# A change to a kernel

A Trainium2 kernel in raw Bass. Each change is traced through the code before it is run; then its result is given, and at the end why.

## The inputs

From the reference program:

~~~python
D_MODEL = 1024
BATCH = 1
SEQ = 512
DEPTH = 1
DEC_BATCH = 8
DEC_SEQ = 4
PAST_LEN = 4096
PAGE_SIZE = 128
N_BRANCH = 4
BRANCH_W = D_MODEL // N_BRANCH
GDN_H = 4
GDN_DK = 64
GDN_DV = BRANCH_W // GDN_H
HG_H = 4
HG_DK = 64
HG_DV = BRANCH_W // HG_H
SSD_H = 8
SSD_P = BRANCH_W // SSD_H
SSD_N = 64
SSD_G = 2
ML_H = 4
ML_DK = 64
ML_DV = BRANCH_W // ML_H
CONV_K = 4
CHUNK = 64
D_FF = -(-8 * D_MODEL // (3 * 256)) * 256
EPS = 1e-6
NEG = -1e30
GDN_CONV_W = 2 * GDN_H * GDN_DK + GDN_H * GDN_DV
SSD_CONV_W = SSD_H * SSD_P + 2 * SSD_G * SSD_N
IN_SPLITS = (GDN_CONV_W, GDN_H * GDN_DV, GDN_H, GDN_H,
             HG_H * HG_DK, HG_H * HG_DK, HG_H * HG_DV, HG_H * HG_DV,
             SSD_H * SSD_P, SSD_CONV_W, SSD_H,
             ML_H * ML_DK, ML_H * ML_DK, ML_H * ML_DV, ML_H * ML_DV, ML_H, ML_H,
             N_BRANCH * D_MODEL)
kernel_name = 'hybrid_gdn_hgrn2_ssd_mlstm_step'
~~~

The reference program's inputs, by name, type and shape:

~~~text
x_prompt: float32 [1, 512, 1024]
x_sample: float32 [8, 4, 1024]
c_prompt: float32 [1, 1024]
c_sample: float32 [8, 1024]
state_gdn: float32 [1, 8, 4, 64, 64]
state_gdn_conv: float32 [1, 8, 3, 768]
state_hgrn: float32 [1, 8, 4, 64, 64]
state_ssd: float32 [1, 8, 8, 64, 32]
state_ssd_conv: float32 [1, 8, 3, 512]
state_mlstm_c: float32 [1, 8, 4, 64, 64]
state_mlstm_n: float32 [1, 8, 4, 64]
state_mlstm_m: float32 [1, 8, 4]
ada_w: float32 [1, 1024, 6144]
ada_b: float32 [1, 6144]
norm1_w: float32 [1, 1024]
norm2_w: float32 [1, 1024]
w_in: float32 [1, 1024, 7960]
gdn_conv_w: float32 [1, 4, 768]
gdn_conv_b: float32 [1, 768]
gdn_a_log: float32 [1, 4]
gdn_dt_bias: float32 [1, 4]
gdn_norm_w: float32 [1, 64]
hg_lb_logits: float32 [1, 256]
hg_norm_w: float32 [1, 64]
ssd_conv_w: float32 [1, 4, 512]
ssd_conv_b: float32 [1, 512]
ssd_a_log: float32 [1, 8]
ssd_dt_bias: float32 [1, 8]
ssd_d: float32 [1, 8]
ssd_norm_w: float32 [1, 256]
ml_b_i: float32 [1, 4]
ml_b_f: float32 [1, 4]
ml_norm_w: float32 [1, 64]
w_branch: float32 [1, 4, 256, 1024]
w_out: float32 [1, 1024, 1024]
ffn_w_in: float32 [1, 1024, 5632]
ffn_w_out: float32 [1, 2816, 1024]
final_norm_w: float32 [1024]
~~~

## The kernel

This version passes the check below. Parts that the changes do not touch are left out, as marked.

~~~python
from contextlib import ExitStack
import numpy as np
import concourse.bass as bass
from concourse import mybir
F32 = mybir.dt.float32
F32R = mybir.dt.float32r
U32 = mybir.dt.uint32
ALU = mybir.AluOpType
ACT = mybir.ActivationFunctionType
AX = mybir.AxisListType
P = 128
# ... lines 12 to 18 stand in the diff
HN = TA // 2
NT = T // P
FF = 2816
KF = FF // P
DK = 64
EPS = 1e-6
BIG = 1e30
# ... lines 26 to 32 stand in the diff
BR = [GV, GV + 1, HI, HI + 1, SX, SX + 1, MV, MV + 1]
CONV_G, CONV_S = [0, 1, 2, 3, 4, 5], [18, 19, 20, 21]
R_G, R_S, R_M, NR, R_I, R_B = 4, 32, 64, 96, 96, 100
T_G, T_S, T_M, NCOL = 0, 4, 12, 16
LEVELS = [1, 2, 4, 8, 16, 32]
Y_BANK = [6, 0, 2, 6, 0]
# ... lines 39 to 45 stand in the diff
M_FFA = M_WOUT + KD
M_FFB = M_FFA + 2 * KF
# ... lines 48 to 72 left out
class Chain:
    def __init__(self, sem, stages):
        self.sem, self.stages = sem, stages
        self.at = {(t, name): n for n, (t, name, _) in enumerate(stages)}
    def begin(self, eng, t, name):
        n = self.at[(t, name)]
        if n:
            eng.wait_ge(self.sem, n)
    def after(self, eng, t, name):
        eng.wait_ge(self.sem, self.at[(t, name)] + 1)
# ... lines 83 to 145 left out
def levels_of(t):
    return range(len(LEVELS)) if t < NT else range(2)
# ... lines 148 to 160 stand in the diff
for _u, (_kind, _v) in enumerate(SEQUENCE):
    for _part in {"mix": (2, 3), "ada": (1,), "turn": (0,)}[_kind]:
        _bank = _part % 2 if _kind == "mix" else 0 if _kind == "ada" else 1
        BANK_FREE[(_u, _bank)] = _used.get(_bank, 0)
# ... lines 165 to 167 left out
ADA_READ = {v: RESULT[(u, 1)] + 1 for u, (kind, v) in enumerate(SEQUENCE) if kind == "ada"}
TILE_DONE = [RESULT[(u, 3)] + 1 for u, (kind, v) in enumerate(SEQUENCE) if kind == "mix"]
READ_OF = {g: (u, part) for (u, part), g in RESULT.items()}
def units_through(f):
    return TILE_DONE[2 * MIX_ORDER.index(f // 2) + f % 2]
NEEDS = {
# ... lines 174 to 176 left out
    ("h", PRE, "h_lb2"): [("s", PRE, "s_w")],
    ("s", PRE, "s_tail"): [("x", units_through(21))],
# ... lines 179 to 184 stand in the diff
         "h_b": 2.2, "h_g": 3.0, "h_ls": 2.6, "h_ln": 2.6, "h_silu": 3.0, "s_rb": 3.0, "g_y": 1.7, "s_w": 6.1, "s_whi": 1.1, "s_wlo": 1.3,
         "g_tail": 1.8, "g_silu": 0.8, "s_silu": 0.8,
         "g_tokens": 1.2, "g_rows": 1.6, "g_rowsc": 1.7, "g_bcast": 1.0, "g_decay": 0.66, "g_kk": 0.9, "g_first": 0.8, "g_t1": 0.65, "g_x": 1.0, "g_xc": 0.65,
         "g_sk": 1.2, "g_skc": 1.2, "g_u": 0.45, "g_out": 0.8, "g_outc00": 0.8, "g_outc10": 0.5, "g_outc01": 1.3, "g_outc11": 1.3,
# ... lines 189 to 192 left out
SAMPLE_COSTS = {"g_tokens": 0.9, "g_scale": 1.3, "g_bcast": 0.4, "g_diff": 0.7, "g_decay": 0.34, "g_kk": 0.5, "g_lower": 1.0,
                "g_first": 0.4, "g_t1": 0.3, "g_x": 0.5, "g_xc": 0.3, "g_y": 0.5, "g_upd": 0.8, "g_qk": 0.5, "g_aq": 0.3,
                "g_sk": 0.5, "g_skc": 0.25, "g_u": 2.2, "g_uc": 0.5, "g_ut": 0.4, "g_utc": 3.3, "g_out": 2.2, "g_outc": 0.6,
# ... lines 196 to 198 left out
                "s_outc": 3.0, "s_state": 2.0, "s_statec": 3.5, "m_tok": 0.9, "m_scale": 2.6, "m_bcast": 0.5, "m_diff": 0.7,
                "m_decay": 0.34, "m_qk": 0.5, "m_att": 0.6, "m_out": 4.2, "m_outc": 0.8, "m_den": 0.5, "m_denc": 4.5,
                "m_state": 2.0, "m_statec": 2.7, "m_norm": 0.4, "m_normc": 0.5}
def cost(name, engine, t=0):
    tables = (SAMPLE_COSTS, COSTS) if t == NT else (COSTS,)
    for table in tables:
        for k in range(len(name), 2, -1):
            if name[:k] in table:
                return table[name[:k]]
    return COST[engine]
def shared_order(chains):
    free = {"pe": 0.0, "dve": 0.0, "act": 0.0}
    at = {c: 0 for c in chains}
    when = {}
    ready = {c: 0.0 for c in chains}
    out, unit, part_, evac = [], 0, 0, []
    mix_tiles = [u for u, (kind, _) in enumerate(SEQUENCE) if kind == "mix"]
    split, stage_ = 1, 0
    for e in range(2):
        when[("lo", 0, e)] = 0.0
    left = {c: sum(cost(name, eng, t) + 0.1 for t, name, eng in stages) for c, stages in chains.items()}
    while unit < UNITS or any(at[c] < len(chains[c]) for c in chains):
        best = None
        for c in chains:
            if at[c] >= len(chains[c]):
                continue
            t, name, eng = chains[c][at[c]]
            needs = [when.get(("x", n[1]) if n[0] == "x" else n) for n in NEEDS.get((c, t, name), [])]
            if None in needs:
                continue
            start = max([free[eng], ready[c]] + needs)
            rank = start - WEIGHT * left[c]
            if best is None or rank < best_rank - 1e-9:
                best, best_rank = (start, c, t, name, eng), rank
        if evac:
# ... lines 234 to 245 stand in the diff
            kind, v = SEQUENCE[unit]
            bank = part_ % 2 if kind == "mix" else 0 if kind == "ada" else 1
            needs = [("x", BANK_FREE[(unit, bank)])] if BANK_FREE[(unit, bank)] else []
            if kind == "turn":
# ... lines 250 to 257 stand in the diff
        if c == "x" and name == "read":
            free[eng] = start + 0.5
            when[("x", t + 1)] = free[eng]
            evac.pop(0)
        elif c == "x" and eng != "pe":
            free[eng] = start + 0.7
            when[(name[:2], split, stage_ // 2)] = free[eng] + 0.1
            stage_ += 1
            if stage_ == 4:
                split, stage_ = split + 1, 0
        elif c == "x":
            kind, v = SEQUENCE[t]
            free[eng] = start + {"mix": 1.55, "ada": 0.9, "turn": 0.9}[kind]
            if kind == "mix" and part_ % 2:
                when[("half", v, part_ // 2)] = free[eng] + 0.1
            if (unit, part_) in RESULT:
                evac.append((free[eng] + 0.1, RESULT[(unit, part_)]))
# ... lines 275 to 277 left out
        else:
            free[eng] = start + cost(name, eng, t)
            ready[c] = free[eng] + 0.1
            when[(c, t, name)] = ready[c]
            at[c] += 1
            left[c] -= cost(name, eng, t) + 0.1
        out.append((c, t, name, eng))
# ... lines 285 to 287 left out
def trunk(nc, A, O):
    ctx = ExitStack()
    with ctx:
        ctx.enter_context(nc.allow_non_contiguous_dma(reason="state vectors, a few KB"))
        def sb(name, shape):
            return ctx.enter_context(nc.sbuf_tensor(name, shape, F32))
        def sem(name):
            return ctx.enter_context(nc.semaphore(name))
        ps = ctx.enter_context(nc.psum_tensor("ps", [P, 8, 512], F32))
# ... lines 297 to 321 left out
        twice = [("ring", [P, R, SLOT]),
                 ("hT", [P, KD, TA]),
                 ("pj", [P, 30, TA]),
                 ("scr", [P, SCR]),
                 ("high", [P, KD, TA])]
        guards = [nc.sbuf_tensor(name, shape, F32) for name, shape in twice]
        ring, hT, pj, scr, _ = (g.__enter__() for g in guards)
        for g in reversed(guards):
            g.__exit__(None, None, None)
        ring_parts, hT_parts, pj_parts, scr_parts, h_hi = (ctx.enter_context(nc.sbuf_tensor(name + "_parts", shape, F32R)) for name, shape in twice)
        x_out = nc.dram_tensor("x_scratch", [P, KD * TA], F32, kind="Internal").ap()
        def part(at, n):
            return scr[:, at:at + n]
        ada_rows = part(4744, 2048)
        cT = part(C0 - 256, KD * 32).rearrange("p (k b) -> p k b", b=32)
# ... lines 337 to 349 stand in the diff
        g_acc, g_hist, g_spad, g_tail = part(0, 1088), part(1088, 768), part(1856, 336), part(2192, 768)
        bD, bKd, bV, bQ, bDen = part(B0, 512), part(B0 + 2048, 512), part(B0 + 2560, 256), part(B0 + 2816, 512), part(B0 + 1536, 256)
        S_s1 = part(B0 + 512, P).rearrange("k (j v) -> k j v", j=4)
# ... lines 353 to 362 stand in the diff
        w_hi, w_lo = ([scr_parts[:, B0 + (2 * e + q) * PIECE:B0 + (2 * e + q + 1) * PIECE] for e in range(2)] for q in range(2))
        def mix_weights(i, e):
            n, c = load_of[("mixer", i // 2)], i % 2
            return (b[:, n % R, :].rearrange("p (k c) -> p k c", k=KD)[:, 4 * e:4 * e + 4, c * P:(c + 1) * P] for b in (ring, ring_parts))
        def mix_hi(e):
            return wx_hi[:, e, :].rearrange("p (k c) -> p k c", c=P)
        m_hi = [pj_parts[:, f, :] for f in MERGED_HI]
        m_lo = [pj_parts[:, f, :] for f in MERGED]
        f_hi = [pj_parts[:, i, :] for i in range(8)] + [h_hi[:, i, :] for i in range(8)] + [h_lo[:, i, :] for i in range(KF - 16)]
        f_lo = [pj_parts[:, 8 + i, :] for i in range(KF)]
# ... lines 373 to 375 left out
        gates = [pj[:, f, :] for f in GBUF] + [Er[:, :], Vr[:, :]]
        def piece(m):
            if m < M_GATE:
                n, e = first["z"] + m // 2, m % 2
                return n, ring[:, n % R, :].rearrange("p (k c) -> p k c", k=KD)[:, :, e * P:(e + 1) * P]
            if m < M_WOUT:
                n, e = first["gate"] + (m - M_GATE) // 2, m % 2
# ... lines 383 to 404 left out
        d_q = {n: sem(f"d_q_{n}") for n in ("gdn", "hgrn", "ssd", "mlstm")}
# ... lines 406 to 408 left out
        w_split_hi, w_split = sem("w_split_hi"), sem("w_split")
        w_done = sem("w_done")
        gate_read = sem("gate_read")
# ... lines 412 to 414 left out
        z_ready = sem("z_ready")
        q_out = {n: sem(f"q_out_{n}") for n in ("ssd", "gdn", "hgrn", "mlstm")}
# ... lines 417 to 425 left out
        x_done, x_read = sem("x_done"), sem("x_read")
# ... lines 427 to 436 left out
        gdn = Chain(gdn_s, [s for t in (PRE, *PAIRS) for s in gdn_stages(t)])
        hgrn = Chain(hgrn_s, [s for t in (PRE, *PAIRS) for s in hgrn_stages(t)])
        rest = Chain(rest_s, [s for t in (PRE, *tiles) for s in ssd_stages(t)] + [s for t in tiles for s in mlstm_stages(t)])
# ... lines 440 to 448 left out
        for kind, count in phases:
            first[kind] = n
            n += count
        counts = dict(phases)
        window, last_unit, load_of = [("ada1", n) for n in range(8)], {}, {}
        for u, (kind, v) in enumerate(SEQUENCE):
            if kind == "mix" and v % 2 == 0:
                load_of[("mixer", v // 2)] = len(window)
                window.append(("mixer", v // 2))
            if kind == "mix":
                last_unit[("mixer", v // 2)] = RESULT[(u, 3)]
            if kind == "ada":
                for e in range(2):
                    load_of[("ada2", 2 * v + e)] = len(window)
                    window.append(("ada2", 2 * v + e))
                    last_unit[("ada2", 2 * v + e)] = RESULT[(u, 1)]
        tiles_before = {"wout": 0, "ffa": 8, "ffb": 30}
        def landed(eng, slot, n):
            if isinstance(n, int):
                eng.wait_ge(w_in_slot[slot], 32 * (n // R + 1))
            else:
                eng.wait_ge(w_in_slot[slot], n * (32 // R) + (32 - slot * (32 // R)))
        block = ctx.enter_context(nc.Block())
        @block.sync
        def _(sp):
# ... lines 474 to 480 left out
            def load(kind, slot, idx):
                full = ring[:, slot, :]
                if kind in ("ada1", "ada2", "mixer", "z", "wout"):
                    src = kp({"ada1": "ada_w", "ada2": "ada_w", "mixer": "w_in", "z": "w_in", "wout": "w_out"}[kind])
                    if kind in ("mixer", "z"):
                        c0 = GROUP_COLS[(MIX_ORDER if kind == "mixer" else Z_ORDER)[idx]]
# ... lines 487 to 521 left out
            for idx in range(counts["ada1"]):
# ... lines 523 to 530 left out
            for at, name, c in ((R_G, "gdn_dt_bias", 0), (R_S, "ssd_dt_bias", 0), (R_M, "ml_b_f", 0),
                                (R_G, "gdn_a_log", 1), (R_S, "ssd_a_log", 1), (R_M, "ml_b_i", 2)):
# ... lines 533 to 539 stand in the diff
                if held == "ada1":
                    sp.wait_ge(w_used, hidx + 1)
                else:
                    sp.wait_ge(x_done, last_unit[(held, hidx)] + 1)
                load(kind, n % R, idx)
                if n == 11:
                    pre.after(sp, 0, "xc7")
                    sp.dma_start(x_out, part(0, KD * TA)).then_inc(d_xout, 16)
                    sp.dma_start(s_hist[0:3 * NB, :], A["state_ssd_conv"][0].rearrange("b k c -> (b k) c")).then_inc(d_hist, 16)
                    pre.after(sp, 0, "norm1")
                    sp.wait_ge(d_xout, 16)
                    sp.dma_start(g_hist[0:3 * NB, :], A["state_gdn_conv"][0].rearrange("b k c -> (b k) c")).then_inc(d_hist, 16)
                if n == 14:
                    for p in range(2):
                        for q in range(2):
                            at, h = slice(q * DK, (q + 1) * DK), 2 * p + q
                            for Qx, name, d in ((Q_g, "state_gdn", "gdn"), (Q_h, "state_hgrn", "hgrn")):
                                sp.dma_start(Qx[at, p], A[name][0, :, h].rearrange("b k v -> k b v")).then_inc(d_q[d], 16)
                            sp.dma_start(Q_n[at, p, :], A["state_mlstm_n"][0, :, h].rearrange("b k -> k b")).then_inc(d_q["mlstm"], 16)
# ... lines 559 to 565 stand in the diff
            stored_at = [0]
            def store(dst, src):
# ... lines 568 to 573 left out
            def qheads(dst, S, name):
                for p in range(2):
                    for q in range(2):
                        sp.dma_start(dst[:, 2 * p + q].rearrange("b k v -> k b v"), S[q * DK:(q + 1) * DK, p]).then_inc(q_out[name], 16)
            def lift_weights(d):
# ... lines 579 to 585 stand in the diff
                    store(O[5][0, 0, 4 * g + j], S_s[g * DK:(g + 1) * DK, j])
            hgrn.after(sp, NT, "h_statec")
# ... lines 588 to 590 left out
            gdn.after(sp, NT, "g_statec")
            qheads(O[10][0], Q_g, "gdn")
            heads(O[2][0, 0], S_g)
            rest.after(sp, NT, "m_normc")
            lift_weights(1)
            qheads(O[15][0], Q_c, "mlstm")
# ... lines 597 to 599 left out
                    store(O[16][0, :, 2 * p + q].rearrange("b k -> k b"), Q_n[q * DK:(q + 1) * DK, p, :])
                    store(O[8][0, 0, 2 * p + q].unsqueeze(1), S_n[q * DK:(q + 1) * DK, p, 0:1])
# ... lines 602 to 608 stand in the diff
                if idx >= 8 and idx % 2 == 0:
                    lift_weights(idx // 2 - 2)
            for idx in range(R):
                sp.wait_ge(w_split, M_GATE + 2 * (counts["gate"] - R + idx) + 2)
# ... lines 613 to 615 left out
            for idx in range(R):
                sp.wait_ge(w_split, M_WOUT + 2 * idx + 2)
                load("ffa", slot_of("ffa", idx), idx)
            with sp.Fori(0, 4) as i:
                for r in range(R):
                    sp.wait_ge(w_split, i * (2 * R) + (M_FFA + 2 * r + 2))
                    load("ffa", slot_of("ffa", r), i * R + (R + r))
            for idx in range(5 * R, counts["ffa"]):
                sp.wait_ge(w_split, M_FFA + 2 * (idx - R) + 2)
                load("ffa", slot_of("ffa", idx), idx)
            for idx in range(R):
                sp.wait_ge(w_split, M_FFB - 2 * (R - idx) + 2)
                load("ffb", slot_of("ffb", idx), (idx % 2, idx // 2))
            with sp.Fori(0, 3) as i:
                for r in range(R):
                    sp.wait_ge(w_split, i * R + (M_FFB + r + 1))
# ... lines 632 to 638 left out
            for name, n in (("ssd", 8), ("gdn", 4), ("hgrn", 4), ("mlstm", 4)):
                sp.wait_ge(q_out[name], 16 * n)
# ... lines 641 to 643 left out
        def _(pool):
# ... lines 645 to 653 left out
            for chain, name, tl, po, so, d in ((gdn, "g_tailc", g_tail, O[3], O[11], d_tail_g), (rest, "s_tailc", s_tail, O[6], O[14], d_tail_s)):
                chain.after(pool, PRE, name)
# ... lines 656 to 660 left out
        def _(pe):
# ... lines 662 to 677 left out
            pre.after(pe, 0, "ctc")
# ... lines 679 to 705 left out
            def unit_part(u, part_):
# ... lines 707 to 726 left out
                else:
                    pe.wait_ge(x_read, ADA_READ[v])
                    for c in range(4):
                        last = mm(ps[:, bank, c * 9:(c + 1) * 9], rstd[:, c * P:(c + 1) * P], sum_groups)
                if (u, part_) in RESULT:
                    last.then_inc(x_done, 1)
# ... lines 733 to 756 left out
            def gdn_pe():
# ... lines 758 to 908 left out
                outputs(t, 4, lambda h: g_u[0:w, h * DK:(h + 1) * DK], D_, S_g, Q_g, qs, 0).then_inc(gdn_s, 1)
# ... lines 910 to 1024 left out
            def hgrn_pe():
# ... lines 1026 to 1031 left out
                for t in PAIRS[:-1]:
# ... lines 1033 to 1037 left out
                    for n in levels_of(t):
                        hgrn.begin(pe, t, f"h_qk{n}")
                        pair_scores(f(hQK), f(hQK)).then_inc(hgrn_s, 1)
# ... lines 1041 to 1080 left out
                for n in levels_of(t):
                    hgrn.begin(pe, t, f"h_qk{n}")
                    block_scores(t, 6, f(hQK), f(hQK)).then_inc(hgrn_s, 1)
# ... lines 1084 to 1092 left out
                outputs(t, 6, lambda h: hV[0:w, h * DK:(h + 1) * DK], hD[0:w, 0:4 * w].rearrange("m (h l) -> m h l", h=4),
                        S_h, Q_h, f(hQ), 0).then_inc(hgrn_s, 1)
                yield
                hgrn.begin(pe, t, "h_state")
                q_increments(hKd, h_Ue, 6).then_inc(hgrn_s, 1)
                yield
            def rest_pe():
# ... lines 1100 to 1120 left out
                for t in range(NT + 1):
# ... lines 1122 to 1174 left out
                    pe.wait_ge(d_q["ssd"], 128)
# ... lines 1176 to 1194 left out
                for t in range(NT + 1):
# ... lines 1196 to 1229 left out
                    else:
                        rest.begin(pe, t, "m_out")
                        pe.wait_ge(d_q["mlstm"], 128)
# ... lines 1233 to 1258 left out
            def product(m, bank, hi, lo, start=True, stop=True, at=None, tiles_split=None, tiles=act_split):
                pe.wait_ge(w_split, (m if at is None else at) + 1)
# ... lines 1261 to 1273 left out
            for k in range(M_WOUT + LAG):
                if k < M_WOUT:
                    if k >= 2:
                        pe.wait_ge(gate_read, k - 1)
# ... lines 1278 to 1364 left out
        def _(act):
            pre.begin(act, 0, "silc")
            act.wait_ge(d_c, 32)
            act.activation(ctok(pj)[0:NB + 1, :], ctok(pj)[0:NB + 1, :], ACT.Silu).then_inc(pre_s, 1)
            def ada_out(b):
                act.activation(ada_rows[:, b * 512:(b + 1) * 512], ps[:, (2, 3, 6, 7)[b], :], ACT.Copy)
            for d in range(KD):
# ... lines 1372 to 1375 left out
                act.activation(xT0[:, d, 0:T], ps[:, 0, :], ACT.Copy)
                act.activation(xT0[:, d, T:TA], ps[:, 1, 0:NS], ACT.Copy)
# ... lines 1378 to 1387 left out
            two = lambda b: b.rearrange("p (h n) -> p h n", h=2)
            rsqrt(pre, "rs1", two(rstd[:, :]), ps[:, 4:6, 0:HN], 1.0 / D)
            def weights_high(i, e):
# ... lines 1391 to 1395 left out
                elif i:
                    act.wait_ge(x_done, TILE_DONE[i - 1])
                act.activation(mix_hi(e), raw, ACT.Copy).then_inc(x_split_hi, 1)
# ... lines 1399 to 1402 left out
            act.activation(h_hi[:, :, T:TA], hT[:, :, T:TA], ACT.Copy).then_inc(h_split_hi, 1)
# ... lines 1404 to 1407 left out
            def read_group(g):
                act.wait_ge(x_done, g + 1)
                u, part_ = READ_OF[g]
# ... lines 1411 to 1416 stand in the diff
                else:
                    c0 = 16 + 4 * v
                    act.activation(mod[:, c0:c0 + 4, :].rearrange("p c b -> p (c b)"), ps[:, 1, 0:36], ACT.Copy).then_inc(x_read, 1)
            def gdn_act():
                for n, f in enumerate(CONV_G):
                    gdn.begin(act, PRE, f"g_silu{n}")
                    act.activation(pj[:, f, :], g_acc[:, 544 * (n % 2):544 * (n % 2 + 1)], ACT.Silu).then_inc(gdn_s, 1)
                    yield
                for n in range(4):
                    gdn.begin(act, PRE, f"g_l2r{n}")
                    x = part(2176 + 544 * n, TA)
                    act.activation(two(x), ps[:, 4:6, 0:HN], ACT.Ln, bias=colp[:, 3:4])
# ... lines 1429 to 1431 left out
                for t in PAIRS:
# ... lines 1433 to 1437 left out
                    act.activation(gT[0:w, 0:n4], ps[0:w, 4, 0:n4], ACT.Copy).then_inc(gdn_s, 1)
                    yield
                    for n in levels_of(t)[1:]:
                        gdn.begin(act, t, f"g_xc{n}")
                        act.activation(gX[0:w, 0:n4], ps[0:w, 4, 0:n4], ACT.Copy).then_inc(gdn_s, 1)
                        yield
                    gdn.begin(act, t, "g_skc")
                    if t < NT:
                        act.activation(g_w[:, 0:256], ps[:, 4, P:P + 256], ACT.Copy)
                        act.activation(g_sk.rearrange("k (j b x) -> k b j x", j=2, b=2),
                                       ps[:, 4:6, :].rearrange("k b (a x) -> k b a x", x=P)[:, :, 0:4:3, :], ACT.Copy)
                        act.drain().then_inc(gdn_s, 1)
                    else:
                        act.activation(g_sk[:, 0:2 * w], ps[:, 4, 0:2 * w], ACT.Copy).then_inc(gdn_s, 1)
                    yield
            def hgrn_act():
# ... lines 1454 to 1461 left out
                rest.after(act, PRE, "s_w")
                for m in range(2):
                    act.activation(kg[:, m, :], pj[:, HF + m, :], ACT.Sigmoid, scale=-1.0)
                for m in range(2):
                    act.activation(pj[:, HQ + m, :], pj[:, HQ + m, :], ACT.Silu)
                act.drain().then_inc(hgrn_s, 1)
                yield
                a_, b_ = part(C0, TA), part(C0 + 544, TA)
# ... lines 1470 to 1478 left out
                for t in PAIRS:
                    w = 2 * P if t < NT else NS
                    for n in levels_of(t):
                        hgrn.begin(act, t, f"h_dec{n}")
                        act.activation(hEf[:, 0:2 * w], hEf[:, 0:2 * w], ACT.Exp).then_inc(hgrn_s, 1)
                        yield
                    hgrn.begin(act, t, "h_dec")
                    act.activation(hQ[:, 0:2 * w].rearrange("k (p l) -> k p l", p=2), pj[:, HF:HF + 2, t * P:t * P + w], ACT.Exp)
                    act.activation(hEf[:, 0:2 * w], hEf[:, 0:2 * w], ACT.Exp)
                    act.drain().then_inc(hgrn_s, 1)
                    yield
            def rest_act():
                rest.begin(act, PRE, "s_whi")
                act.wait_ge(d_wsm, 80)
                act.activation(wsm_hi, wsm, ACT.Copy).then_inc(rest_s, 1)
# ... lines 1494 to 1497 left out
                act.activation(two(Vr[0:32, :]), ps[R_I:P, 2:4, 0:HN], ACT.Sigmoid)
# ... lines 1499 to 1512 left out
                for n, f in enumerate(CONV_S):
                    rest.begin(act, PRE, f"s_silu{n}")
                    act.activation(pj[:, f, :], s_acc[:, 544 * (n % 2):544 * (n % 2 + 1)], ACT.Silu).then_inc(rest_s, 1)
# ... lines 1516 to 1530 left out
            def high(m, at=None, n_at=None):
                n, src = piece(m)
                landed(act, n % R, n if n_at is None else n_at)
                if m >= 2:
                    act.wait_ge(w_done, (m if at is None else at) + (-1))
                hi, _ = parts(m)
                act.activation(hi, src, ACT.Copy).then_inc(w_split_hi, 1)
            rest.after(act, NT, "m_normc")
# ... lines 1539 to 1548 stand in the diff
                    act.wait_ge(lin_read, k - len(gates) + 1)
                act.activation(two(gates[k % len(gates)]), ps[:, 2 * (k % 2):2 * (k % 2) + 2, 0:HN], ACT.Sigmoid).then_inc(gate_read, 1)
# ... lines 1551 to 1564 stand in the diff
                                       scale=1.0 / (P if n == 2 else DK), bias=colp[:, 3:4])
                    act.drain().then_inc(mid_s, 1)
# ... lines 1567 to 1569 left out
            act.drain()
            for z in (GZ, GZ + 1, HG, HG + 1):
# ... lines 1572 to 1584 stand in the diff
            for j in range(KD):
                high(M_WOUT + j + 2)
            rsqrt(mid, "rs2", two(rstd[:, :]), ps[:, 4:6, 0:HN], 1.0 / D)
            act.wait_ge(normed, KD + 2)
            act.activation(h_hi[:, :, T:TA], hT[:, :, T:TA], ACT.Copy).then_inc(high_done, 1)
# ... lines 1590 to 1592 left out
            def ff_act(i, r, last=False):
                e = r % 2
                m = M_FFA + 2 * ((r + 1) % R) if not last else M_FFB
                for q in range(2):
                    at = i * 2 + (M_FFA + 2 + q)
                    high(m + q, at=at, n_at=i + (first["ffa"] + 1) if not last else None)
                    if q == 0:
                        act.wait_ge(w_done, i * 2 + (M_FFA + 1))
                        act.wait_ge(lin_read, i + (4 * KD - 1))
                        act.activation(two(pair_buf[e][:, :]), ps[:, 2 * e:2 * e + 2, 0:HN], ACT.Silu).then_inc(tile_read, 1)
# ... lines 1603 to 1606 left out
            for k in range(8):
                act.activation(f_hi[k], pj[:, 8 + k, :], ACT.Copy).then_inc(act_hi, 1)
            ff_act(KF - 1, 1, last=True)
            mid.after(act, 0, "ffac")
            for k in range(8, KF):
                act.activation(f_hi[k], pj[:, 8 + k, :], ACT.Copy).then_inc(act_hi, 1)
            with act.Fori(0, 3) as i:
                for r in range(R):
                    high(M_FFB + (2 + r) % R, at=i * R + (M_FFB + 2 + r), n_at=i * R + (first["ffb"] + 2 + r))
            for q in range(2):
                high(M_FFB + 14 + q)
            rsqrt(mid, "rs3", two(rstd[:, :]), ps[:, 4:6, 0:HN], 1.0 / D)
            mid.after(act, 0, "colc3")
# ... lines 1620 to 1624 left out
        def _(dve):
# ... lines 1626 to 1630 left out
            def ts(out, a, s1, s2, op0, op1=None):
                r = dve.tensor_scalar(out, a, s1, s2, op0, *([op1] if op1 is not None else []))
# ... lines 1633 to 1717 left out
            two = lambda b: b.rearrange("p (h n) -> p h n", h=2)
# ... lines 1719 to 1823 left out
            def hgrn_pre():
# ... lines 1825 to 1855 left out
                a_, b_ = part(C0, TA), part(C0 + 544, TA)
# ... lines 1857 to 1900 left out
            def gdn_dve():
                yield from gdn_pre()
                for t in PAIRS[:-1]:
                    c = slice(t * P, (t + 2) * P)
                    v = lambda x: x.rearrange("m (h l) -> m h l", h=8)
                    U_, L_, D_, A_ = v(gU), v(gL), v(gD), v(gAt)
                    f = lambda x: x.rearrange("k (p l) -> k p l", p=2)
                    tok = lambda x: x.rearrange("m (j h v) -> m j h v", j=2, h=4)
                    by_head = lambda kind: cols[:, t:t + 2, kind, T_G:T_G + 4].unsqueeze(3).to_broadcast([P, 2, 4, DK])
# ... lines 1910 to 1918 stand in the diff
                    done(gdn)
                    yield
# ... lines 1921 to 1935 left out
                    tt(by_q(gAt), ps[:, 4:6, 0:256], by_q(gD), MUL)
# ... lines 1937 to 1941 left out
                    yield
                    lv = levels_of(t)
# ... lines 1944 to 1950 stand in the diff
                        yield
                    yield from gdn_prompt_dve(t)
# ... lines 1953 to 1955 left out
                U_, L_, D_, A_ = v(gU), v(gL), v(gD), v(gAt)
# ... lines 1957 to 1974 left out
                tt(gAt[0:w, 0:4 * l].rearrange("m (q x) -> m q x", q=2), ps[0:w, 4:6, 0:2 * l],
# ... lines 1976 to 1981 left out
                lv = levels_of(t)
                for n in lv[1:]:
                    gdn.begin(dve, t, f"g_upd{n}")
                    dve.tensor_tensor(gU[0:w, 0:4 * l], gU[0:w, 0:4 * l], ps[0:w, 5, 0:4 * l], SUB)
                    if n != lv[-1]:
# ... lines 1987 to 2000 left out
                cp(g_u[0:w, 0:256], ps[0:w, 4, 0:256])
                spread(g_Ue, lambda h: g_u[0:w, h * DK:(h + 1) * DK], 4, DK)
# ... lines 2003 to 2014 left out
            def gdn_prompt_dve(t):
                heads = lambda x: x.rearrange("m (p q v) -> m q p v", p=2, q=2)
                for j in range(2):
                    c = slice((t + j) * P, (t + j + 1) * P)
                    for b in range(2):
                        r = half(b)
                        gdn.begin(dve, t, f"g_uc{j}{b}")
                        dve.tensor_tensor(heads(g_ub[b][r, :]), ps[r, 4:6, 0:P].rearrange("m q (p v) -> m q p v", p=2),
# ... lines 2023 to 2038 left out
            def hgrn_dve():
                yield from hgrn_pre()
                for t in PAIRS:
# ... lines 2042 to 2048 left out
                    E_ = f(hEf)
# ... lines 2050 to 2056 left out
                    dve.tensor_tensor(heads(hD), score, every(in_block(K_ID64, t)), MUL)
# ... lines 2058 to 2060 left out
                    for n in levels_of(t):
# ... lines 2062 to 2064 left out
                        out, e = pairs(f(hQK)), pairs(E_)
# ... lines 2066 to 2070 left out
                        dve.copy_predicated(heads(hD), every(in_block(K_M64 + n * DK, t).bitcast(U32)), score)
# ... lines 2072 to 2081 left out
                    if t < NT:
                        dve.tensor_copy(eH[:, :, 0:4], f(hQ)[:, :, DK - 1:2 * P:DK])
                    else:
                        keep_last(eH, f(hQ), t, w, 2)
                    dve.drain()
                    dve.tensor_tensor(f(hQ), f(hQ), pj[:, HQ:HQ + 2, c], MUL)
                    done(hgrn)
                    yield
                    hgrn.begin(dve, t, "h_tokc")
# ... lines 2091 to 2097 stand in the diff
                        states = (S_h, S_h1, S_h2, S_h3, S_h)
                        hgrn.begin(dve, t, "h_outc0")
# ... lines 2100 to 2105 left out
                        carry(S_h, S_h3, eH, 3)
# ... lines 2107 to 2115 left out
                    spread(h_Ue, lambda h: hV[0:w, h * DK:(h + 1) * DK], 4, DK)
# ... lines 2117 to 2265 left out
            gdn.after(dve, NT, "g_statec")
            hgrn.after(dve, NT, "h_statec")
            rest.after(dve, NT, "m_normc")
# ... lines 2269 to 2271 left out
            def low(m, at=None):
                _, src = piece(m)
                hi, lo = parts(m)
                dve.wait_ge(w_split_hi, (m if at is None else at) + 1)
                dve.tensor_tensor(lo, src, hi.bitcast(F32), SUB).then_inc(w_split, 1)
            for m in range(3):
                low(m)
            for n in range(4):
# ... lines 2280 to 2286 stand in the diff
                        tt(o, o, pj[:, gate_t + f, :], MUL)
                    dve.tensor_tensor(rms[n][f], o, o, MUL)
                done(mid)
                low(n + 3)
            for n in range(4):
                gate_t = (GZ, HG, SZ, MO)[n]
# ... lines 2293 to 2296 left out
                    stt(o, o, vt[:, wn:wn + 1], rms[n][f], MUL, MUL)
                low(n + 7)
# ... lines 2299 to 2305 stand in the diff
                dve.drain().then_inc(branch_ready, 1)
            low(11)
# ... lines 2308 to 2311 left out
            for k in range(4 * KD):
                if M_GATE + k + LAG + 1 < M_WOUT + 2:
                    low(M_GATE + k + LAG + 1)
                dve.wait_ge(lin_done, k + 1)
                dve.wait_ge(gate_read, M_GATE + k + 1)
                lift = ps[:, 4 + 2 * (k % 2):6 + 2 * (k % 2), 0:HN]
                gate_t = two(gates[k % len(gates)])
                out = merged_t(pj, k // 4)
                if k % 4 == 0:
                    dve.tensor_tensor(two(out), gate_t, lift, MUL).then_inc(lin_read, 1)
                    dve.drain()
                else:
                    dve.tensor_tensor(two(Rr[:, :]), gate_t, lift, MUL).then_inc(lin_read, 1)
# ... lines 2325 to 2336 left out
            def residual(pieces, d, c0):
# ... lines 2338 to 2340 left out
                n1 = T - HN
                dve.scalar_tensor_tensor(out=xT[:, d, 0:HN], in0=ps[:, 2 * par, 0:HN], scalar=gt[:, 0:1], in1=xT[:, d, 0:HN], op0=MUL, op1=ADD)
                dve.scalar_tensor_tensor(out=xT[:, d, HN:T], in0=ps[:, 2 * par + 1, 0:n1], scalar=gt[:, 0:1], in1=xT[:, d, HN:T], op0=MUL, op1=ADD)
                m = Rr[:, 0:NS].rearrange("p (b t) -> p b t", t=ND)
                tt(m, ps[:, 2 * par + 1, n1:HN].rearrange("p (b t) -> p b t", t=ND), gt[:, 1:9].unsqueeze(2).to_broadcast([P, NB, ND]), MUL)
# ... lines 2346 to 2356 left out
            mid.after(dve, 0, "rs2")
# ... lines 2358 to 2368 left out
            def ff_dve(i, r, last=False):
# ... lines 2370 to 2376 left out
                dve.tensor_tensor(two(out), two(pair_buf[e][:, :]), ps[:, 4 + 2 * e:6 + 2 * e, 0:HN], MUL).then_inc(lin_read, 1)
# ... lines 2378 to 2450 left out
~~~

## The check

Each version is built for the chip and then run in the instruction-level simulator with its race detector on. The run must end, and the outputs must be finite and agree with the reference within bounds. A version can fail by a data race, a semaphore race, a deadlock, NaN or inf, wrong values, a read of memory that it has not written, or a refusal by the build. The simulator fills memory that was never written with NaN and refuses most reads of bytes that still belong to an earlier tile.

## Change 1, to the kernel above

~~~diff
--- before.py
+++ after.py
@@ -12,7 +12,7 @@
 D = 1024
 KD = D // P
 T = 512
-B0, C0, SCR = 5632, 9216, 12672
+B0, C0, SCR = 5120, 8704, 11264
 NB, ND = 8, 4
 NS = NB * ND
 TA = T + NS
@@ -26,7 +26,9 @@
 R = 4
 SLOT = 2048
 MIX_ORDER = [0, 1, 2, 9, 10, 4, 5, 6, 11, 12, 13]
-Z_ORDER = [8, 3, 7, 14]
+EARLY = 2 * len(MIX_ORDER)
+MIX_ORDER += [8, 14]
+Z_ORDER = [3, 7]
 GROUP_COLS = [0, 256, 512, 768, 1032, 1288, 1544, 1800, 2056, 2312, 2568, 2832, 3088, 3344, 3600]
 C_GB, C_GA, C_DT, C_MI, C_MF, C_GATE = 1024, 1028, 2824, 3856, 3860, 3864
 GQ, GK, GV, GZ, HQ, HF, HI, HG, SZ, SX, SB, SC, MQ, MK, MV, MO = 0, 2, 4, 6, 8, 10, 12, 14, 16, 18, 20, 21, 22, 24, 26, 28
@@ -39,7 +41,7 @@
 MERGED, MERGED_HI = [0, 1, 2, 3, 6, 7, 8, 9], [14, 15, 16, 17, 28, 29, 4, 5]
 GBUF = [10, 11, 24, 25, 20, 21]
 Z_TILES = [2 * g + c for g in Z_ORDER for c in range(2)]
-LAG = 4
+LAG = 8
 PIECE = KF // 2 * P
 M_GATE = len(Z_TILES)
 M_WOUT = M_GATE + 4 * KD
@@ -148,13 +150,14 @@
 def blocks_of(t):
     return [slice(0, DK), slice(DK, P)] if t < NT else [slice(0, NS)]
 SEQUENCE = []
-for _n in range(2 * len(MIX_ORDER)):
+for _n in range(EARLY):
     SEQUENCE.append(("mix", _n))
     if _n >= 8 and _n % 2 == 1:
         SEQUENCE.append(("ada", _n // 2 - 4))
     if _n >= 10 and _n % 2 == 0:
         SEQUENCE.append(("turn", _n // 2 - 5))
 SEQUENCE += [("turn", 6), ("ada", 7), ("turn", 7)]
+SEQUENCE += [("mix", _n) for _n in range(EARLY, 2 * len(MIX_ORDER))]
 UNITS = len(SEQUENCE)
 PARTS = {"mix": 4, "ada": 2, "turn": 1}
 RESULT, GROUPS, BANK_FREE, _used = {}, 0, {}, {}
@@ -179,6 +182,7 @@
     ("s", 0, "m_tok"): [("x", units_through(27))],
 }
 WEIGHT = 0.003
+FILL = 0.7
 COST = {"pe": 1.2, "dve": 1.2, "act": 0.9}
 COSTS = {"g_scale": 2.3, "g_diff": 1.5, "g_lower": 3.0, "g_upd": 1.9, "g_uc": 0.5, "h_diag": 1.8, "h_sc": 1.1,
          "h_add": 1.8, "s_diff": 1.4, "s_att": 1.8, "s_conv": 3.6, "g_conv": 3.6, "s_ri": 4.0, "g_l2sq": 2.4, "g_l2m": 2.4,
@@ -234,12 +238,13 @@
             start = max(free["act"], evac[0][0])
             if best is None or start <= best[0]:
                 best = (start, "x", evac[0][1], "read", "act")
-        if split < len(mix_tiles):
+        late = when.get(("s", NT, "s_statec"))
+        if split < (EARLY if late is None else len(mix_tiles)):
             e, side = stage_ // 2, stage_ % 2
             need = ("hi", split, e) if side else ("half", split - 1, e)
             if need in when:
                 eng = "dve" if side else "act"
-                start = max(free[eng], when[need])
+                start = max(free[eng], when[need], late if split >= EARLY else 0.0)
                 if best is None or start <= best[0]:
                     best = (start, "x", split, ("lo" if side else "hi") + str(e), eng)
         if unit < UNITS:
@@ -250,8 +255,16 @@
                 needs.append(("x", ADA_READ[v]))
             if kind == "mix":
                 needs.append(("lo", v, part_ // 2))
-            known = all(n in when for n in needs)
-            start = max([free["pe"]] + [when.get(n, 0.0) for n in needs])
+            filler = kind == "mix" and v >= EARLY
+            known = all(n in when for n in needs) and not (filler and late is None)
+            start = max([free["pe"]] + [when.get(n, 0.0) for n in needs] + ([late + 4.0] if filler and late else []))
+            if filler and known:
+                for c in chains:
+                    if at[c] < len(chains[c]):
+                        t, name, eng = chains[c][at[c]]
+                        begin = max(free[eng], ready[c]) + (0.0 if eng == "pe" else cost(name, eng, t) + 0.1)
+                        if begin < start + FILL:
+                            known = False
             if known and (best is None or start < best[0]):
                 best = (start, "x", unit, f"part{part_}", "pe")
         start, c, t, name, eng = best
@@ -337,13 +350,13 @@
         xT0 = part(0, KD * TA).rearrange("p (k n) -> p k n", n=TA)
         xT = xT0
         Q_s, Q_g, Q_h, Q_c = (pj[:, f:f + 2, :].rearrange("k a n -> k (a n)")[:, 0:1024].rearrange("k (p b v) -> k p b v", p=2, b=NB)
-                              for f in Z_TILES[::2])
-        wx_hi = pj_parts[:, Z_TILES[-2]:Z_TILES[-1] + 1, :].rearrange("p a n -> p (a n)")[:, 0:1024].rearrange("p (e c) -> p e c", e=2)
+                              for f in (SZ, GZ, HG, SB))
+        wx_hi = ctx.enter_context(nc.sbuf_tensor("wx_hi", [P, 2, 512], F32R))
         vrow = part(4488, 2 * P).rearrange("p (a c) -> p a c", a=2)
         wsm = part(C0, KD * P).rearrange("p (k r) -> p k r", k=KD)
         wsm_lo, wsm_hi = (scr_parts[:, at:at + KD * P].rearrange("p (k r) -> p k r", k=KD) for at in (C0, C0 + KD * P))
         gT, gU, gX, gL, gD, gAt, g_vb, g_kn, g_kd, g_qs = (part(512 * n, 512) for n in range(10))
-        g_u, g_u1 = part(5120, 256), part(5376, 256)
+        g_u, g_u1 = gAt[:, 0:256], gAt[:, 256:512]
         g_kb, g_w, g_sk = gX, gX, gT
         g_ub = (g_u, g_u1)
         g_Ue = part(0, 2048)
@@ -353,10 +366,11 @@
         S_cn1 = part(B0 + 640, 256).rearrange("k (s p v) -> k s p v", s=2, p=2)
         b_Ue = part(B0, 2048)
         s_acc, s_spad, s_tail, s_hist = part(B0, 1088), part(B0 + 1088, 224), part(B0 + 1312, 512), part(B0 + 2720, 512)
-        hD, hQK, hEf, hQ = (part(C0 + 512 * n, 512) for n in range(4))
-        hKdV = part(C0 + 2048, 1024)
-        S_h1, S_h2, S_h3 = (part(C0 + 3072 + P * n, P).rearrange("k (p v) -> k p v", p=2) for n in range(3))
-        hKd, hV = hKdV[:, 0:256], hKdV[:, 256:512]
+        hD, hQ, hQK, hEf = (part(C0 + 512 * n, 512) for n in range(4))
+        hKdV = part(C0 + 1024, 1024)
+        S_h1, S_h2, S_h3 = (part(C0 + 2048 + P * n, P).rearrange("k (p v) -> k p v", p=2) for n in range(3))
+        hKdV_s = part(C0 + 2048, 512)
+        hKd, hV = hKdV_s[:, 0:256], hKdV_s[:, 256:512]
         h_Ue = part(C0, 2048)
         hrow2 = part(C0 + 1600, 512)
         h_lo = hT_parts[:, :, :]
@@ -533,7 +547,7 @@
                 w = A[name].shape[1]
                 sp.dma_start(colp[at:at + w, c:c + 1], A[name].rearrange("o h -> h o")).then_inc(d_row, 16)
             sp.dma_start(hrow[64:68, 0:NB * 5:5], A["state_mlstm_m"][0].rearrange("b h -> h b")).then_inc(d_st, 16)
-            loads = window + [("z", n) for n in range(R)]
+            loads = window + [("z", n) for n in range(counts["z"])]
             for n in range(8, len(loads)):
                 kind, idx = loads[n]
                 held, hidx = loads[n - R]
@@ -559,7 +573,7 @@
                     for g in range(2):
                         for j in range(4):
                             sp.dma_start(Qs(Q_s)[g * DK:(g + 1) * DK, j], A["state_ssd"][0, :, 4 * g + j].rearrange("b n v -> n b v")).then_inc(d_q["ssd"], 16)
-            sp.wait_ge(x_done, TILE_DONE[-1])
+            rest.after(sp, NT, "s_statec")
             for p in range(2):
                 for q in range(2):
                     sp.dma_start(Q_c[q * DK:(q + 1) * DK, p], A["state_mlstm_c"][0, :, 2 * p + q].rearrange("b k v -> k b v")).then_inc(d_q["mlstm"], 16)
@@ -579,7 +593,6 @@
                 if d >= 2:
                     sp.wait_ge(lin_done, 4 * (d - 1))
                 sp.dma_start(wb_slot[d % 2], A["w_branch"][0].rearrange("n (k p) c -> p (n k) c", p=P)[:, :, d * P:(d + 1) * P]).then_inc(d_wb[d % 2], 16)
-            rest.after(sp, NT, "s_statec")
             for g in range(2):
                 for j in range(4):
                     sp.dma_start(O[13][0, :, 4 * g + j].rearrange("b n v -> n b v"), Qs(Q_s)[g * DK:(g + 1) * DK, j]).then_inc(q_out["ssd"], 16)
@@ -602,7 +615,10 @@
             store(O[9][0].rearrange("o h -> h o"), MTr[R_M:R_M + 4, T - 1:T])
             store(O[17][0].rearrange("b h -> h b"), MTr[R_M:R_M + 4, T + ND - 1:TA:ND])
             for idx in range(counts["gate"]):
-                sp.wait_ge(w_split, 2 * idx + 2)
+                if idx < 2:
+                    sp.wait_ge(x_done, TILE_DONE[EARLY + 2 * idx + 1])
+                else:
+                    sp.wait_ge(w_split, 2 * idx - 2)
                 load("gate", slot_of("gate", idx), idx)
                 if idx == 7:
                     sp.dma_start(part(0, KD * TA), x_out).then_inc(d_xin, 16)
@@ -1411,6 +1427,8 @@
                 kind, v = SEQUENCE[u]
                 if kind == "mix":
                     f, h = 2 * MIX_ORDER[v // 2] + v % 2, part_ % 2
+                    if f == SZ:
+                        act.wait_ge(q_out["ssd"], 128)
                     act.activation(pj[:, f, h * HN:(h + 1) * HN], ps[:, h, 0:HN], ACT.Copy).then_inc(x_read, 1)
                 elif kind == "ada":
                     act.activation(rstd[:, 0:512], ps[:, 0, :], ACT.Copy).then_inc(x_read, 1)
@@ -1539,10 +1557,10 @@
             high(0)
             hgrn.after(act, NT, "h_statec")
             high(1)
-            def z_out(m, func):
+            def z_out(m):
                 act.wait_ge(w_done, m + 1)
-                act.wait_ge(*((q_out["ssd"], 128), (q_out["gdn"], 64), (q_out["hgrn"], 64), (q_out["mlstm"], 64))[m // 2])
-                act.activation(two(pj[:, Z_TILES[m], :]), ps[:, 2 * (m % 2):2 * (m % 2) + 2, 0:HN], func).then_inc(gate_read, 1)
+                act.wait_ge(q_out[("gdn", "hgrn")[m // 2]], 64)
+                act.activation(two(pj[:, Z_TILES[m], :]), ps[:, 2 * (m % 2):2 * (m % 2) + 2, 0:HN], ACT.Copy).then_inc(gate_read, 1)
             def gate_out(k):
                 act.wait_ge(w_done, M_GATE + k + 1)
                 if k >= len(gates):
@@ -1551,14 +1569,16 @@
             def merged_high(d):
                 act.wait_ge(merged, d + 1)
                 act.activation(m_hi[d], merged_t(pj, d), ACT.Copy).then_inc(act_hi, 1)
-            for m in range(2):
-                high(m + 2)
-                z_out(m, ACT.Silu)
-            for m in range(2, M_GATE):
+            for z in (SZ, SZ + 1):
+                act.activation(pj[:, z, :], pj[:, z, :], ACT.Silu).then_inc(z_ready, 1)
+            for m in range(M_GATE + 2):
                 n = m - 2
                 high(m + 2)
-                z_out(m, ACT.Copy)
-                if n < 4:
+                if m < M_GATE:
+                    z_out(m)
+                else:
+                    gate_out(m - M_GATE)
+                if n >= 0:
                     mid.begin(act, 0, f"o_rs{n}")
                     for f in range(2):
                         act.activation(two(rms[n][f]), ps[:, 4 + 2 * f:6 + 2 * f, 0:HN], ACT.Ln,
@@ -1572,13 +1592,17 @@
                 act.activation(pj[:, z, :], pj[:, z, :], ACT.Silu).then_inc(z_ready, 1)
             for z in (MO, MO + 1):
                 act.activation(pj[:, z, :], pj[:, z, :], ACT.Sigmoid).then_inc(z_ready, 1)
-            for k in range(4 * KD):
+            for k in range(2, 4 * KD):
+                if k == GBUF.index(SB):
+                    act.wait_ge(q_out["mlstm"], 64)
                 if k == len(GBUF):
                     act.wait_ge(branch_ready, 1)
                 high(M_GATE + k + 2)
                 gate_out(k)
                 if k >= LAG + 4 and (k - LAG) % 4 == 0 and k < 4 * KD - 3:
                     merged_high((k - LAG) // 4 - 1)
+            for d in range((4 * KD - 4 - LAG) // 4, 6):
+                merged_high(d)
             act.wait_ge(lin_done, 4 * KD - 3)
             merged_high(6)
             merged_high(7)
@@ -1910,9 +1934,6 @@
                     by_q = lambda x: x.rearrange("m (q x) -> m q x", q=2)
                     m8_ = lambda n: in_block(K_M64 + n * DK, t).unsqueeze(1).to_broadcast([P, 8, DK])
                     gdn.begin(dve, t, "g_scale")
-                    if t == 0:
-                        dve.memset(g_ub[0][DK:P, :], 0.0)
-                        dve.memset(g_ub[1][0:DK, :], 0.0)
                     dve.tensor_tensor(tok(g_vb), tok(ps[:, 5, :]), by_head(2), MUL)
                     dve.tensor_tensor(tok(g_kn), tok(ps[:, 4, :]), by_head(3), MUL)
                     dve.tensor_tensor(tok(g_kd), tok(ps[:, 4, :]), by_head(1), MUL)
@@ -1944,7 +1965,10 @@
                     for n in lv[1:]:
                         gdn.begin(dve, t, f"g_upd{n}")
                         dve.tensor_tensor(gU, gU, ps[:, 5, :], SUB)
-                        if n != lv[-1]:
+                        if n == lv[-1]:
+                            dve.memset(g_ub[0][DK:P, :], 0.0)
+                            dve.memset(g_ub[1][0:DK, :], 0.0)
+                        else:
                             dve.tensor_tensor(gT, gT, ps[:, 4, :], SUB)
                             dve.tensor_tensor(L_, A_, m8_(n + 1), MUL)
                         done(gdn)
@@ -2091,7 +2115,7 @@
                     if t < NT:
                         dve.tensor_copy(hKdV.rearrange("m (j x) -> m j x", j=2), ps[:, 6:8, :])
                     else:
-                        dve.tensor_copy(hKdV[0:m, 0:512], ps[0:m, 6, :])
+                        dve.tensor_copy(hKdV_s[0:m, :], ps[0:m, 6, :])
                     done(hgrn)
                     yield
                     if t < NT:
@@ -2280,7 +2304,7 @@
                 gate_t = (GZ, HG, SZ, MO)[n]
                 mid.begin(dve, 0, f"o_sq{n}")
                 if n == 2:
-                    dve.wait_ge(gate_read, 2)
+                    dve.wait_ge(z_ready, 2)
                 for f in range(2):
                     o = pj[:, BR[2 * n + f], :]
                     if n == 2:
@@ -2299,7 +2323,7 @@
             for n in range(4):
                 gate_t = (GZ, HG, SZ, MO)[n]
                 if n != 2:
-                    dve.wait_ge(z_ready, (2, 4, 4, 6)[n])
+                    dve.wait_ge(z_ready, (4, 6, 2, 8)[n])
                     for f in range(2):
                         o = pj[:, BR[2 * n + f], :]
                         tt(o, o, pj[:, gate_t + f, :], MUL)
~~~

### Trace

1. Hunks in order.
   - B0/C0/SCR shrink to 5120/8704/11264.
   - MIX_ORDER gains groups 8 and 14 after EARLY=22. Z_ORDER becomes [3, 7].
   - LAG goes 4→8, and M_GATE is now 4.
   - SEQUENCE puts mix units 22..25 last, and shared_order gains the filler rules.
   - Q_c moves to pj 20,21, and wx_hi gets its own tensor.
   - g_u/g_u1 move into gAt. The h buffers are repacked, with a new hKdV_s.
   - All z loads join the window. The Q_c load and the ssd store now hang on s_statec, and the gate-load waits change.
   - read_group waits q_out["ssd"]. z_out and gate_out, SZ Silu, the loop from k=2 and the merged_high tail change.
   - The g_ub memsets move to the last g_upd. The z_ready counts change.

2. Scratch bounds. The gdn buffers are 10×512 = 5120 = B0. s_hist ends at B0+3232 = 8352, below cT at 8448. Both S_h3 (C0+2432) and hKdV_s (C0+2560 = 11264 = SCR) fit. The last weight piece ends at B0+4·1408 = 10752. wx_hi adds 4096 B per partition while scr gives back 1408·4 = 5632 B, so the total falls.

3. Does g_u in gAt destroy a live operand? gAt feeds `dve.tensor_tensor(L_, A_, m8_(n + 1), MUL)` only for n up to lv[-2]. The memsets come at lv[-1], after that on the same engine, and `gdn.begin` has waited for the PE stage before it. `outputs` takes D_, which is gD. Each pair rewrites gAt, and each pair now clears rows 64..127 of half 0 and rows 0..63 of half 1, so the zeros are fresh every time. In the sample tile, g_Ue covers 0..2048 and g_u starts at 2560, so spread does not write over its source.

4. Does hKdV over hQK and hEf overlap live data? It is written at h_tokc, after h_dec, and the later stages shown use hD, hQ, hKdV and eH. The chain is serial, so PE's transpose source has been read by then. The next pair's levels refill hQK and hEf. In the sample tile S_h1..3 are idle, so hKdV_s is free. h_Ue covers C0..C0+2048, so it no longer touches hKd/hV, which start at 2048, and it still follows `outputs`.

5. Window loads. There are 8+13+16 = 37 entries, then z0 = 37 and z1 = 38. Entries 31..34 are ada2 12..15, 35 is mixer 11 and 36 is mixer 12. z0 and z1 wait on entries 33 and 34, both early units. SP therefore leaves this loop with no late unit needed. The first gate load is 39, as before (35+4), so ring slots in the later phases do not move.

6. Gate loads. idx 0 reuses entry 35's slot and waits TILE_DONE[23]. idx 1 waits TILE_DONE[25] for entry 36. idx 2 waits w_split ≥ 2, which is z pieces 0 and 1. idx 4 waits 6, which is pieces 4 and 5 of gate 0. All match.

7. The x reload at idx 7 follows w_split ≥ 12, where it used to be 16. Does it overwrite norm scratch still being read? Count 12 is low(11), and that stands after `dve.drain().then_inc(branch_ready, 1)`. The weaker wait is still behind the norms' drain. Lines 2308 to 2311 are unseen.

8. Late reads. Tile SZ holds Q_s. `act.wait_ge(q_out["ssd"], 128)` needs eight DMAs of 16, and SP issues eight after s_statec. On the way SP waits only for s_statec, and the shared order places the late units after s_statec, so there is no cycle. SZ+1 is read later on the same queue.

9. Q_c on SB, SC. It is loaded after `rest.after(sp, NT, "s_statec")`, the end of the ssd work on those tiles. d_q["mlstm"] is 4·16 + 4·16 = 128. The gates reuse tile 20 at k = 4 behind q_out["mlstm"] ≥ 64, and SP reaches that store after m_normc without needing a gate.

10. SZ Silu has no drain before it. Is it ordered after the ACT copy that wrote SZ? Units 24 and 25 reuse banks 0 and 1 behind x_read of unit 23, and ACT's MO reads wait on x_done from those parts. That orders every SZ copy first. MO's Sigmoid comes after `act.drain()`. DVE reads SZ after z_ready ≥ 2. The later counts 4, 6 and 8 match the order SZ, GZ, HG, MO.

11. Pieces and LAG. ACT issues high(0), high(1), then high(2..7) in m = 0..5, then high(8) at k = 2, with no gap and no repeat. gate_read is incremented in piece order. The first lift low is 4+0+8+1 = 13, as before (8+0+4+1).
    - A middle trip, k = 12: gate_out waits lin_read ≥ 5, which is lift 4. PE can issue that by gate 12, since lifts trail by 8 and need no gate 12 output.
    - DVE's low(M_GATE+13) for lift 4 needs high(17), issued at k = 11.
    - Last: low(37) at lift 24 needs the high at k = 31, and gate_out(31) needs lin_read 24, which is lift 23. It closes.

12. lift_weights(2) at idx 8 waits lin_done ≥ 4. Lift 3 goes with gate 11, and gates to 17 are already loaded. At idx 14, lin_done ≥ 16 goes with gate 23, also loaded. merged_high runs d = 0..4 at k = 12..28, then 5 from the new range, then 6 and 7: all eight, once each.

13. The scheduler. Can best stay None? A filler comes after every early unit, so the chains' x needs are present or sit in evac, which is selectable. Could the loop end with unread evac entries? It takes a filler placed after all chains end, or shortly before. The 16 parts of 1.55 have five mlstm tiles to fit into, with m_scale (2.6 in the sample tile), m_outc and m_denc (4.5 there) leaving PE idle, so that looks unlikely.

14. PE's first z product writes banks 0 and 1, which the last MO reads used. It waits w_split 1, through high(0), which ACT issues after m_normc. Whether PE also waits on x_read stands in left-out lines; mlstm stages lie between under the expected placement. This stays a residual risk.

15. Weighing. No fault is established in the printed lines. The riskiest new access is the late copy into SZ over Q_s, closed by the q_out["ssd"] wait. Next comes the earlier x reload, closed by low(11) behind the drain. What remains is the ordering of the last bank reads and the unseen scratch users. The forecast is that the version passes.

Verdict before the run: it passes the check (chance of passing: 73 in 100).

### Result

The version deadlocked.

~~~text
DeadlockException: Deadlock detected!
simulate(): machine quiescent with 8 timeline(s) still parked — deadlock:
  Core 0: ACT waits for SP, SP waits for PE, PE waits for ACT.
  The program has branches, so an instruction said to be still to come may never run.
  Core 0: ACT is stuck at I-9197 (EventSemaphore, just before kernel.py:1414): w_in_slot3 (Sem148) is 256 and must be >= 288. SP I-215 (DMACopy, kernel.py:505) would add 16, but SP is stuck at it; 21 more instructions would add to it.
  Core 0: SP is stuck at I-215 (DMACopy, kernel.py:505): x_done (Sem152) is 56 and must be >= 57. PE I-3247 (Matmult, kernel.py:679) would add 1, but comes 16 instructions after I-3230, where PE is stuck; 11 more instructions would add to it.
  Core 0: PE is stuck at I-3230 (EventSemaphore, just before kernel.py:679): x_read (Sem153) is 54 and must be >= 55. ACT I-9200 (Activation, kernel.py:1432) would add 1, but comes 2 instructions after I-9197, where ACT is stuck; 13 more instructions would add to it.
  Core 0: DVE is stuck at I-10662 (TensorTensor, kernel.py:1712): x_split_hi (Sem131) is 44 and must be >= 45. ACT I-9198 (Activation, kernel.py:1414) would add 1, but comes 1 instruction after I-9197, where ACT is stuck; 7 more instructions would add to it.
  Core 0: PL is stuck at I-11928 (EventSemaphore, just after kernel.py:675): barrier_Pool_Activation_PE_DVE_SP_gather (Sem96) is 0 and must be >= 4. SP I-11925 (Drain) would add 1, but comes 193 instructions after I-215, w
~~~

## Trying a fix

ACT's line asks `w_in_slot3` for 288 = 32·(35 // 4 + 1): window entry 35, mixer 11. SP's line withholds that load until `x_done` is 57, the result of entry 31's ada 6 (44 mix, 7 ada, 6 turn results). PE's line needs `x_read` 55 to free bank 0 for ada 6; ACT's read of group 54 adds it, but the shared order puts it behind the high part of split 22. DVE's 45 belongs to that split too. The PL line is cut. `if split < (EARLY if late is None else len(mix_tiles))` lets split 22 in after `s_statec` and mix 21's first half, and nothing asks for ada 6. Entry 36 waits on entry 32, also ada 6. A repair can order every late split behind ada 6. `late` gates both late splits and fillers, so mending it there covers all and keeps the loads early.

~~~diff
--- before.py
+++ after.py
@@ -239,5 +239,6 @@
             if best is None or start <= best[0]:
                 best = (start, "x", evac[0][1], "read", "act")
-        late = when.get(("s", NT, "s_statec"))
+        ends = [when.get(n) for n in (("s", NT, "s_statec"), ("x", ADA_READ[6]))]
+        late = None if None in ends else max(ends)
         if split < (EARLY if late is None else len(mix_tiles)):
             e, side = stage_ // 2, stage_ % 2
~~~

`("x", ADA_READ[6])` is recorded when group 56 is read, so ACT's read of group 54 and PE's ada 6 stand before split 22, and SP can load entries 35 and 36. The early units never need `late`, so the scheduler keeps a choice. No count or buffer changes. The risk is in the late phase, which the deadlock hid: the last bank reads, the copy over Q_s, reads left in `evac`, or unseen scratch users. Passing is somewhat likelier than not. Chance of passing: 66 in 100.

The patched version passed the check.

The pass confirms that the cycle is gone and that the order could be built; the patched version was not run on a chip. The patch cures the fault. It asks slightly more than the load does: the read of group 56 must also be placed, not just ada 6 on PE. The change's parts all stay. `while unit < UNITS or any(at[c] < len(chains[c]) for c in chains):` still does not require `evac` to be empty.

## Why change 1 failed

A shared order is free of deadlock when every wait points backward in it, waits through another engine's queue included. Here the late split asked only for its half and `late`, while half 21 precedes ada 6 in `SEQUENCE`. The hold through the ring slot stood in no need of `shared_order`.

Before the change these lines were protected by order alone: the last mixer load, entry 30, reuses the slot of entry 26, which belongs to ada 4. PE runs ada 4 before mix 19, whose half split 20 needs.

The code's own waits decide the case. They form a cycle through in-order engine streams, so a chip would hang too (not run).

The trace in hindsight. Step 5 came closest: it listed "Entries 31..34 are ada2 12..15, 35 is mixer 11", yet asked only what z0 and z1 wait for, and not what frees the slots of entries 35 and 36. Step 8 is false where it says that on the way "SP waits only for s_statec": before that point in its stream SP must also issue those two loads, so "so there is no cycle" did not follow. Step 13 assumed that "A filler comes after every early unit". That holds for PE units, but the splits on ACT are placed separately, without the `filler` test, and can precede the reads of early units. Following entry 35 through SP, PE and ACT would have shown the missing dependency. Step 4 has a smaller slip: h_Ue "no longer touches hKd/hV" suggests that it did before, but the old `hKdV` already began at C0+2048, where `h_Ue` ends.

To carry over. When late units are appended to a ring-fed static order, work out for each new load which earlier use frees its slot, and check that every instruction waiting for that load, splits as well as matmuls, is ordered after all that its own engine must still do before that use can finish.
